# A change to a kernel

A Trainium2 kernel in raw Bass. Each change is traced through the code before it is run; then its result is given, and at the end why.

## The inputs

From the reference program:

~~~python
D_MODEL = 1024
BATCH = 1
SEQ = 256
DEPTH = 2
N_MIXERS = 2
N_GLA_LAYERS = (DEPTH + 1) // 2
N_SB_LAYERS = DEPTH // 2
D_FF = 2816
EPS = 1e-6
GLA_HEADS = 4
GLA_DK = D_MODEL // 2
GLA_DV = D_MODEL
GLA_HK = GLA_DK // GLA_HEADS
GLA_HV = GLA_DV // GLA_HEADS
GLA_GATE_RANK = 16
GLA_GATE_TAU = 16.0
GLA_CHUNK = 64
GLA_IN_COLS = GLA_DK + GLA_DK + GLA_DV + GLA_DV + GLA_GATE_RANK
SB_HEADS = 16
SB_HD = D_MODEL // SB_HEADS
SB_QBLOCK = 128
SB_IN_COLS = 3 * D_MODEL
DEPTH_2 = 1
D_MIX = D_MODEL
D_CONV = D_MIX // 2
D_ATTN = D_MIX - D_CONV
CONV_WIDTH = 3
CONV_GROUPS = 8
HEAD_DIM = 64
V_DIM = 2 * HEAD_DIM
N_HEADS = D_ATTN // V_DIM
Q_WIDTH = N_HEADS * 2 * HEAD_DIM
D_IN = 3 * D_CONV + 2 * Q_WIDTH + N_HEADS * V_DIM
Q_BLOCK = 128
N_EXPERT_GROUPS = 4
EXPERTS_PER_GROUP = 8
TOP_K = 2
D_EXPERT = D_MODEL // 2
_drawn_inputs = setup_inputs
def setup_inputs(seed=0):
    out = dict(first_inputs(seed))
    for name, value in second_inputs(seed + 1).items():
        if name != "x":
            out[name + "_2"] = value
    return out
def setup_inputs(seed=0):
    import zlib
    import numpy as np
    out = dict(_drawn_inputs(seed))
    spreads = {}
    factors = {'conv_out_g_2': 12.511,
     'q_norm_g_2': 4.094,
     'k_norm_g_2': 4.936,
     'lambda_k2_2': 3.907,
     'attn_subln_g_2': 13.408,
     'lambda_q1_2': 2.948,
     'ffn_norm_g_2': 5.352}
    for name, (base, spread) in spreads.items():
        noise = np.random.default_rng([zlib.crc32(name.encode()), seed]).standard_normal(out[name].shape)
        drawn = base * np.exp(spread * noise) if base else spread * noise
        out[name] = __import__('jax').numpy.asarray(drawn.astype(out[name].dtype))
    for name, factor in factors.items():
        out[name] = (out[name] * factor).astype(out[name].dtype)
    return out
~~~

## The kernel

This version passes the check below. Parts that the changes do not touch are left out, as marked.

~~~python
from contextlib import ExitStack
import numpy as np
import concourse.bass as bass
from concourse import mybir
F32 = mybir.dt.float32
F32R = mybir.dt.float32r
I32 = mybir.dt.int32
U32 = mybir.dt.uint32
ALU = mybir.AluOpType
ACT = mybir.ActivationFunctionType
AX = mybir.AxisListType.X
P = 128
TOKENS = 256
TT = TOKENS // P
D = 1024
KD = D // P
EPS = 1e-6
BANK = 512
# ... lines 19 to 22 left out
N_CHUNKS = D_FF // CHUNK
FFN_PIECES = 3 * N_CHUNKS
IN_CHUNKS = 6
# ... lines 26 to 30 left out
GLA_COLS = IN_CHUNKS * BANK + GLA_RANK
# ... lines 32 to 37 left out
DA_HEADS, DA_HD, DA_V = 4, 64, 128
D_CONV = 512
# ... lines 40 to 42 left out
NEG = -1e30
GROUPS, PER_GROUP, EXPERTS = 4, 8, 32
# ... lines 45 to 55 left out
FIRST_PIECE = {}
# ... lines 57 to 62 left out
def build(nc, t, out):
    ctx = ExitStack()
    with ctx:
# ... lines 66 to 85 left out
        proj = sb("proj", [P, TT, GLA_COLS])
# ... lines 87 to 93 left out
        rstd = sb("rstd", [P, TT])
# ... lines 95 to 115 left out
            def take(self, n):
                self.at += n
                assert self.at <= SCRATCH, self.at
                return scratch[:, self.at - n:self.at]
        psum = ctx.enter_context(nc.psum_tensor("psum", [P, 8, BANK], F32))
        def banks(a, n=1):
            return psum[:, a:a + n, :].rearrange("p b n -> p (b n)")
# ... lines 123 to 133 left out
        pool_step, dve_step, act_step = sem("pool_step"), sem("dve_step"), sem("act_step")
# ... lines 135 to 138 left out
        x_half, x6_ready, squares, rstd_ready, h_ready = (sem(n) for n in ("x_half", "x6_ready", "squares", "rstd_ready",
# ... lines 140 to 145 left out
        in_first, in_copied = sem("in_first"), [sem("in_copied0"), sem("in_copied1")]
        g = {n: sem("gla_" + n) for n in ("rank", "rank_sb", "rankT", "rankT_sb", "z", "z_read", "ln", "qkT", "q_sb",
                                          "k_sb", "diff", "decay", "scaled", "scores", "kept", "out", "sq", "silu", "summed", "roots")}
        s = {n: sem("sb_" + n) for n in ("consts", "qT", "kT", "q_sb", "k_sb", "z", "masked", "ln", "sp", "sums", "w")}
        m = {n: sem("mix_" + n) for n in ("cleared", "lam", "lam_exp", "sq", "sum", "root", "qk", "qkT", "qk_sb", "dots", "bias",
                                          "exp", "a", "aT", "aT_sb", "u", "shifted", "conv", "out")}
# ... lines 152 to 158 stand in the diff
        ffns = [(t[f"ffn{1 + i % 2}_w_gate"][i // 2], t[f"ffn{1 + i % 2}_w_up"][i // 2],
                 t[f"ffn{1 + i % 2}_w_down"][i // 2]) for i in range(4)]
        gain_rows = [t["mix_norm"], t["ffn2_norm"], t["attn_norm_g_2"], t["ffn_norm_g_2"]]
# ... lines 162 to 174 left out
        def piece_loads(sp, p, r, parts):
            if p >= RING or not isinstance(r, int):
                sp.wait_ge(split, p - RING + 1 + scales_with(r, 3))
            for dst, src in parts:
                sp.dma_start(dst, src).then_inc(landed_of(p, r)[0], 16)
        def round_piece(act, p, r=0):
# ... lines 181 to 183 left out
            act.activation(high[:, p % RING, :], raw_of(p), ACT.Copy).then_inc(rounded, 1)
        def split_piece(dve, p, r=0):
            dve.wait_ge(rounded, p + 1 + scales_with(r, 3))
            dve.tensor_tensor(low[:, p % RING, :], raw_of(p), high[:, p % RING, :].bitcast(F32),
                              ALU.subtract).then_inc(split, 1)
# ... lines 189 to 192 left out
        def gate_up_parts(p, w_gate, w_up, half, col):
            dst = raw_of(p).rearrange("p (k n) -> p k n", k=4)
# ... lines 195 to 197 left out
        def down_parts(p, w_down, row):
            dst = raw_of(p).rearrange("p (k n) -> p k n", k=2)
            src = w_down[bass.ds(row, 2 * P), :].rearrange("(k p) n -> p k n", p=P)
            return [(dst[:, i, :], src[:, i, :]) for i in range(2)]
        def in_parts(p, w, half, n, name):
            if name == "sb_in" and n < SB_QK_CHUNKS:
                dst = raw_of(p).rearrange("p (k n) -> p k n", k=4)
# ... lines 205 to 207 left out
            dst = raw_of(p).rearrange("p (k n) -> p k n", k=4)
# ... lines 209 to 266 left out
        def root_act(act, k, tt=1):
# ... lines 268 to 270 left out
        def rstd_dve(dve, k, tt=1):
# ... lines 272 to 274 left out
        def have_rstd(eng, k, tt=1):
            eng.wait_ge(rstd_ready, root_no(k, tt) + 1)
# ... lines 277 to 279 left out
        def normed_x(dve, k, tt):
            dve.wait_ge(gain_loaded, 32)
            have_rstd(dve, k, tt)
            wait_x(dve, k, tt, 1)
            to = x if k == 6 else h
            dve.scalar_tensor_tensor(to[:, tt, :], x[:, tt, :], rstd[:, tt:tt + 1], gain[:, 0 if k == 6 else 1, :], ALU.mult,
                                     ALU.mult).then_inc(x6_ready if k == 6 else h_ready, 1)
# ... lines 287 to 415 left out
        def down_tile(pe, p, tt, start=False):
# ... lines 417 to 426 left out
        AS = N_CHUNKS + 1
# ... lines 428 to 561 left out
        IN_ORDER = ["gla_in", "sb_in", "mix_in"]
# ... lines 563 to 911 left out
        OUT_BANK = [7, 4, 5, 6]
# ... lines 913 to 928 left out
        def sb_pe(pe):
# ... lines 930 to 963 left out
            def outs(j):
                pe.wait_ge(s["w"], SB_UNITS if j else 2)
                for c in in_copied:
                    pe.wait_ge(c, done + (5 if j < 2 else 6))
                dst = banks(OUT_BANK[j])
                for i in range(2):
                    u = 2 * j + i
                    w = by_head(sw[u])
                    for late in range(2):
                        for a in range(UNIT):
                            v = proj[:, late, SB_V + (UNIT * u + a) * SB_HD:SB_V + (UNIT * u + a + 1) * SB_HD]
                            at = i * TOKENS
                            to = dst[a * SB_HD:(a + 1) * SB_HD, at + late * P:at + TOKENS]
                            src = w[:, a, TOKENS:HEAD_COLS] if late else w[:, a, 0:TOKENS]
                            ins = pe.matmul(to, v, src, start=i == 0 and not late, stop=bool(late), skip_group_check=True)
                ins.then_inc(turned, 1)
# ... lines 980 to 1001 left out
        def sb_act(act, step):
            b, done = FIRST_PIECE["sb_in"], IN_CHUNKS * IN_ORDER.index("sb_in")
# ... lines 1004 to 1017 left out
            for n in range(IN_CHUNKS):
# ... lines 1019 to 1029 left out
                act.activation(proj[:, 0, n * BANK:(n + 1) * BANK], banks((2 * n) % 3), ACT.Copy,
                               scale=rstd[:, 0:1]).then_inc(in_copied[0], 1)
# ... lines 1032 to 1039 left out
        def sb_dve(dve, step):
            b, done = FIRST_PIECE["sb_in"], IN_CHUNKS * IN_ORDER.index("sb_in")
# ... lines 1042 to 1082 left out
        HEAD = 3 * P
        mexp = [area.take(2 * HEAD) for _ in range(2)]
        ma = [area.take(HEAD) for _ in range(2)]
        maT = [area.take(HEAD) for _ in range(DA_HEADS)]
        shifted = [area.take(TT * D_CONV) for _ in range(2)]
        conv_w = area.take(CONV_W * D_CONV)
        conv_gain = area.take(D_CONV)
        params = levels[:, :, :].rearrange("p a n -> p (a n)")
        sub_gain, lam_in = params[:, 128:256], params[:, 256:512]
        XC, BG, CG, QK, VV = 0, D_CONV, 2 * D_CONV, 3 * D_CONV, 5 * D_CONV
# ... lines 1093 to 1103 left out
        def both(off, n):
            return proj[:, :, off:off + n]
        def by_tile(v):
            return v.rearrange("p (a n) -> p a n", a=TT)
        def dot_banks(hd):
            return 3 + 2 * (hd % 2)
        CONV_BANK, ATTN_BANK = [4, 6], [5, 7]
        def mix_pe(pe):
            done = IN_CHUNKS * IN_ORDER.index("mix_in")
# ... lines 1113 to 1115 left out
            def dots(hd):
# ... lines 1117 to 1120 left out
                for c in range(2):
                    rows, dst = slice(DA_HD * c, DA_HD * (c + 1)), banks(dot_banks(hd) + c)
                    pe.matmul(dst[:, 0:P], mqT[rows, at:at + P], mkT[rows, at:at + P], start=True, stop=False,
                              skip_group_check=True)
                for c in range(2):
                    rows, dst = slice(DA_HD * c, DA_HD * (c + 1)), banks(dot_banks(hd) + c)
# ... lines 1127 to 1155 left out
                    turn_a(3)
            def turn_half(tt, j):
                dst = banks((ATTN_BANK if j else CONV_BANK)[tt])
# ... lines 1159 to 1185 stand in the diff
                products(0, 1)
                products(1, 0)
                for tt in range(TT):
                    pe.wait_ge(h_ready, H_AT["mix"] + 2 + tt)
# ... lines 1190 to 1193 left out
        def mix_act(act, step):
            b, done = FIRST_PIECE["mix_in"], IN_CHUNKS * IN_ORDER.index("mix_in")
            def copies(n):
                act.wait_ge(in_first, done + n + 1)
                act.activation(proj[:, 0, columns("mix_in", n)], banks((2 * n) % 3), ACT.Copy,
                               scale=rstd[:, 0:1]).then_inc(in_copied[0], 1)
                act.wait_ge(used, b + 2 * n + 2)
                act.activation(proj[:, 1, columns("mix_in", n)], banks((2 * n + 1) % 3), ACT.Copy,
                               scale=rstd[:, 1:2]).then_inc(in_copied[1], 1)
            def qk_root(i):
                for c in in_copied:
                    act.wait_ge(c, done + i + 1)
                if i:
                    act.wait_ge(m["sum"], i)
                act.activation(by_tile(square[:, :]), both(QK + i * D_CONV, D_CONV), ACT.Square).then_inc(m["sq"], 1)
# ... lines 1209 to 1211 left out
            def turned_qk(i):
# ... lines 1213 to 1215 left out
                act.activation((mqT, mkT)[i], banks(3 + 2 * i, 2), ACT.Copy, scale=(q_gain, k_gain)[i]).then_inc(m["qk_sb"], 1)
# ... lines 1217 to 1226 left out
            def turned_a(hd):
                act.wait_ge(m["aT"], hd + 1)
                act.activation(maT[hd], TURN_X[:, 0:HEAD], ACT.Copy).then_inc(m["aT_sb"], 1)
            def piece(i):
                round_piece(act, b + i)
            def conv_root_act():
                act.wait_ge(m["conv"], 1)
                act.activation(both(XC, D_CONV), both(CG, D_CONV), ACT.Square).then_inc(m["sq"], 1)
                act.wait_ge(m["sum"], 3)
                act.activation(conv_root, conv_sum, ACT.Sqrt, scale=8.0 / D_CONV, bias=eps[:, :]).then_inc(m["root"], 1)
            def high_half(tt, j, number):
                act.wait_ge(turned, 4 * MIX_TURN + number)
                act.activation(turn_bank(hT_high, tt, j), banks((ATTN_BANK if j else CONV_BANK)[tt]).rearrange(
                    "p (k n) -> p k n", n=P), ACT.Copy).then_inc(turn_high, 1)
# ... lines 1241 to 1255 left out
            act.activation(lam[:, 2:4], lam[:, 0:2], ACT.Exp).then_inc(m["lam_exp"], 1)
# ... lines 1257 to 1265 left out
            piece(11)
            copies(4)
            piece(12)
# ... lines 1269 to 1276 stand in the diff
            for tt in range(TT):
                act.wait_ge(m["out"], tt + 1)
                act.activation(square[:, tt * D_CONV:(tt + 1) * D_CONV], banks(ATTN_BANK[tt]), ACT.Square).then_inc(m["sq"], 1)
                act.wait_ge(m["sum"], tt + 4)
                act.activation(out_stat(tt, "root"), out_stat(tt, "sum"), ACT.Sqrt, scale=1.0 / DA_V,
# ... lines 1282 to 1286 left out
        def mix_dve(dve, step):
            b, done = FIRST_PIECE["mix_in"], IN_CHUNKS * IN_ORDER.index("mix_in")
            def piece(i):
                split_piece(dve, b + i)
            def prepare():
# ... lines 1292 to 1295 left out
                dve.tensor_reduce(lam[:, 0:2], lam_in[:, 0:128].rearrange("p (a n) -> p a n", n=DA_HD), AX,
                                  ALU.add).then_inc(m["lam"], 1)
            def qk_norm(i):
                dve.wait_ge(m["sq"], i + 1)
                sums = stat[:, 16 * i:16 * i + 16]
                dve.tensor_reduce(sums, square[:, :].rearrange("p (a n) -> p a n", n=DA_HD), AX, ALU.add).then_inc(m["sum"], 1)
# ... lines 1302 to 1307 left out
            def scores(hd):
                bank = dot_banks(hd)
                top = head_stat(hd, "top")
# ... lines 1311 to 1315 left out
                dve.tensor_scalar(head_stat(hd, "bias"), top, -1.0, None, ALU.mult).then_inc(m["bias"], 1)
            def weights(hd):
# ... lines 1318 to 1324 left out
                parts = ((0, 0, P), (1, P, HEAD))
# ... lines 1326 to 1329 left out
                for tt, lo, hi in parts:
                    second = mexp[hd % 2][:, HEAD + lo:HEAD + hi]
                    ins = dve.scalar_tensor_tensor(ma[hd % 2][:, lo:hi], mexp[hd % 2][:, lo:hi], inverse[:, 2 * tt:2 * tt + 1],
                                                   second, ALU.mult, ALU.add)
# ... lines 1334 to 1342 stand in the diff
                step(dve.tensor_tensor(by_tile(shifted[1]), by_tile(shifted[1]), weight(0), ALU.mult))
                step(dve.tensor_tensor(acc, acc, by_tile(shifted[0]), ALU.add))
                step(dve.tensor_tensor(acc, acc, by_tile(shifted[1]), ALU.add))
                for c in in_copied:
# ... lines 1347 to 1362 stand in the diff
                    "p (k n) -> p k n", n=P), turn_bank(hT_high, tt, j).bitcast(F32), ALU.subtract).then_inc(turn_low, 1)
            piece(2)
            prepare()
            piece(3)
            piece(4)
# ... lines 1368 to 1380 left out
            for c in in_copied:
                dve.wait_ge(c, done + 4)
            scores(2)
            dve.tensor_tensor(both(XC, D_CONV), both(XC, D_CONV), both(CG, D_CONV), ALU.mult).then_inc(m["u"], 1)
            piece(10)
            scores(3)
# ... lines 1387 to 1400 stand in the diff
                                  square[:, tt * D_CONV:(tt + 1) * D_CONV].rearrange("p (a n) -> p a n", n=DA_V), AX,
                                  ALU.add).then_inc(m["sum"], 1)
                dve.wait_ge(m["root"], tt + 4)
                step(dve.reciprocal(out_stat(tt, "inverse"), out_stat(tt, "root")))
                for hd in range(DA_HEADS):
# ... lines 1406 to 1409 left out
                ins.then_inc(h_ready, 1)
# ... lines 1411 to 1414 left out
        def mix_pool(pool, step):
            pool.wait_ge(x_half, half_no(5, 1, 1) + 1)
            pool.memset(shifted[0][0:1, 0:D_CONV], 0.0)
            pool.memset(shifted[1][0:2, 0:D_CONV], 0.0).then_inc(m["cleared"], 1)
# ... lines 1419 to 1421 left out
            for dst, src in loads:
                pool.dma_start(dst, src.partition_broadcast(P)).then_inc(mix_loaded, 16)
# ... lines 1424 to 1427 left out
        def mix_conv_pool(pool, step):
            pool.wait_ge(m["u"], 1)
            for rows in (slice(0, EVEN_ROWS), slice(EVEN_ROWS, P)):
                for i in range(2):
                    n = i + 1
                    stop = min(rows.stop, P - n)
                    pool.dma_start(by_tile(shifted[i])[rows.start + n:stop + n, :, :],
                                   both(XC, D_CONV)[rows.start:stop, :, :]).then_inc(m["shifted"], 16)
            for i in range(2):
                n = i + 1
                for r in range(n):
                    pool.dma_start(shifted[i][r:r + 1, D_CONV:2 * D_CONV],
                                   proj[P - n + r:P - n + r + 1, 0, XC:XC + D_CONV]).then_inc(m["shifted"], 16)
        pa = route_tables[:, :]
        taken = [0]
        def take(n, dt=F32):
            taken[0] += n
            assert taken[0] <= 2 * KD * TOKENS
            v = pa[:, taken[0] - n:taken[0]]
# ... lines 1447 to 1457 stand in the diff
        counts, tiles_of = take(3 * EXPERTS), take(3 * EXPERTS)
        count, rank = counts[:, 0:EXPERTS], counts[:, EXPERTS:]
        over, tile_no = tiles_of[:, 0:EXPERTS], tiles_of[:, EXPERTS:]
        over_to, over_from, tile_base = take(EXPERTS), take(EXPERTS), take(EXPERTS)
        place_in, item = take(TT * EXPERTS), take(TT * EXPERTS)
        chosen = take(2 * TT * EXPERTS)
        item_of, place_of = take(2 * TT), take(2 * TT)
        from_slot, first_slot, too_far = take(2 * TT), take(2 * TT), take(2 * TT)
# ... lines 1466 to 1472 stand in the diff
        batch_x = area.take(KD * P).rearrange("p (k n) -> p k n", n=P)
# ... lines 1474 to 1480 stand in the diff
        SPREAD_Y = [banks(2, 2), banks(4, 2)]
        ITEM_GU, ITEM_AT = banks(6)[:, 0:2 * P], banks(6)[:, 2 * P:3 * P]
        ITEM_Y, SPREAD = banks(7)[:, 0:2 * P], banks(7)[:, 2 * P:4 * P]
        QUARTER = D // TILES
        PER_BATCH = 3 * TILES
        def k_of(v, k):
            return v[:, k * TT:(k + 1) * TT]
# ... lines 1488 to 1551 stand in the diff
            step(dve.tensor_scalar(share[:, 0:TT], gap_exp, 1.0, None, ALU.add))
            step(dve.reciprocal(share[:, 0:TT], share[:, 0:TT]))
# ... lines 1554 to 1569 stand in the diff
            step(dve.tensor_scalar(over, over, 0.0, None, ALU.max))
            step(dve.tensor_tensor_scan(over_to, ones[:, 0:EXPERTS], over, 0.0, ALU.mult, ALU.add))
            step(dve.tensor_tensor(over_from, over_to, over, ALU.subtract))
            dve.scalar_tensor_tensor(place_in, tile_no, -float(SLOTS), rank, ALU.mult, ALU.add)
            step(dve.tensor_tensor(tile_base, over_from, iota[:, 0:EXPERTS], ALU.subtract))
# ... lines 1575 to 1596 left out
            for i in range(extra):
                ins = dve.tensor_scalar(batch_over[:, i:i + 1], over_to[:, EXPERTS - 1:EXPERTS], TILES * i + 0.5, None, ALU.is_gt)
            step(ins)
            step(dve.tensor_reduce(plan_f[:, 0:1], batch_over[:, 0:extra], AX, ALU.add))
            step(dve.tensor_scalar(plan_f[:, 0:1], plan_f[:, 0:1], BASE_BATCHES - 1.0, None, ALU.add))
            dve.tensor_copy(plan, plan_f).then_inc(e["plan"], 1)
# ... lines 1603 to 1625 stand in the diff
                for k in range(4 * half, 4 * half + 4):
                    tok = slice(tt * P, (tt + 1) * P)
                    pe.matmul(ROUTE[:, tt * 2 * n:(tt + 1) * 2 * n], hT_high[:, k, tok],
                              router_parts[:, k, :, :].rearrange("p i n -> p (i n)"), start=tt == 0 and k == 0, stop=False,
                              skip_group_check=True)
                    ins = pe.matmul(ROUTE[:, tt * 2 * n:tt * 2 * n + n], hT_low[:, k, tok], router_high[:, k, :],
                                    start=False, stop=False, skip_group_check=True)
                if half == 1 and tt == 1:
                    ins.then_inc(e["logits"], 1)
            first_products(pe, 8, products)
            pe.wait_ge(e["picked"], 1)
            a = [takes_any[:, tt * EXPERTS:(tt + 1) * EXPERTS] for tt in range(TT)]
# ... lines 1638 to 1644 stand in the diff
            eng.wait_ge(e["plan"], 1)
            return eng.value_load(plan[0:1, 0:1], min_val=BASE_BATCHES - 1, max_val=MAX_BATCHES - 1)
# ... lines 1647 to 1658 left out
        def at(b, per, k):
            return b * per + k if isinstance(b, int) else b[0] * per + (b[1] * per + k)
        def pair_parts(i, b, expert):
            if i % 3 == 2:
                dst = pair(i, b).rearrange("p (c n) -> p c n", n=D)
# ... lines 1664 to 1666 left out
            dst = pair(i, b).rearrange("p (w n) -> p w n", w=2)
            return [(dst[:, j, :], experts[j][expert].rearrange("(p k) n -> p k n", k=KD)[:, rows, :].rearrange(
                "p k n -> p (k n)")) for j in range(2)]
        def pair_load(sp, i, b, expert):
            for dst, src in pair_parts(i, b, expert):
                sp.dma_start(dst, src).then_inc(landed_on(i, b), 16)
        def moe_sp(sp):
            sp.wait_ge(h_ready, H_AT["n8"])
# ... lines 1675 to 1707 left out
        def moe_pe(pe):
            route_pe(pe)
            def turn_batch(b):
                pe.wait_ge(e["picks"], at(b, 1, 1))
                for k in range(KD):
                    for tt in range(TT):
                        ins = pe.matmul(BATCH_X[:, k * P:(k + 1) * P],
# ... lines 1715 to 1728 stand in the diff
                        kk = 4 * half + k
                        for c in range(TILES):
                            out_rows = ITEM_GU[c * SLOTS:(c + 1) * SLOTS, :].rearrange("p (w n) -> p w n", w=2)
                            ins = pe.matmul(out_rows, batch_x[:, kk, j * SLOTS:(j + 1) * SLOTS],
                                            w[:, :, k, c * P:(c + 1) * P], start=kk == 0, stop=kk == KD - 1,
                                            skip_group_check=True)
# ... lines 1735 to 1738 left out
            def down(j, b):
# ... lines 1740 to 1746 left out
                for c in range(TILES):
                    for q in range(TILES):
                        ins = pe.matmul(ITEM_Y[q * SLOTS:(q + 1) * SLOTS, :], item_aT[:, c * SLOTS:(c + 1) * SLOTS],
                                        w[:, c, q * QUARTER:(q + 1) * QUARTER], start=c == 0, stop=c == TILES - 1,
                                        skip_group_check=True)
                ins.then_inc(pair_used, 1)
            def scatter(b):
# ... lines 1754 to 1756 left out
                for tt in range(TT):
                    for c in range(2):
                        ins = pe.matmul(SPREAD_Y[tt][:, c * BANK:(c + 1) * BANK], spread[:, tt * P:(tt + 1) * P],
# ... lines 1760 to 1768 stand in the diff
                    down(j, b)
                    if j == 2:
# ... lines 1771 to 1793 stand in the diff
            def result(j, b):
                act.wait_ge(pair_used, b * PER_BATCH + (3 * j + 3))
                for q in range(2):
                    ins = act.activation(batch_y[j * SLOTS:(j + 1) * SLOTS, q * QUARTER:(q + 1) * QUARTER],
                                         ITEM_Y[q * SLOTS:(q + 1) * SLOTS, :], ACT.Copy)
# ... lines 1799 to 1807 left out
        def moe_dve(dve, step):
# ... lines 1809 to 1825 left out
            with dve.Fori(0, n + 1) as b:
# ... lines 1827 to 1831 left out
                for tt in range(TT):
                    dve.wait_ge(e["scattered"], b * TT + (tt + 1))
                    dve.tensor_tensor(x[:, tt, :], SPREAD_Y[tt], x[:, tt, :], ALU.add).then_inc(e["added"], 1)
# ... lines 1835 to 1837 left out
        def _(sp):
# ... lines 1839 to 1852 left out
            for tt in range(TT):
                sp.wait_ge(e["added"], n * TT + (tt + 1))
# ... lines 1855 to 1857 left out
        def _(pool):
            n_steps = [0]
            def step(ins):
                n_steps[0] += 1
                ins.then_inc(pool_step, 1)
                pool.wait_ge(pool_step, n_steps[0])
# ... lines 1864 to 1877 left out
            for dst, src in ((router[:, :, 0:GROUPS], t["w_router_group_2"]), (router[:, :, GROUPS:], t["w_router_expert_2"])):
                pool.dma_start(dst, src[0].rearrange("(k p) n -> p k n", p=P)).then_inc(small_loaded, 16)
# ... lines 1880 to 1904 left out
            def step(ins):
                n_steps[0] += 1
                ins.then_inc(act_step, 1)
                act.wait_ge(act_step, n_steps[0])
# ... lines 1909 to 1939 left out
            def step(ins):
                n_steps[0] += 1
                ins.then_inc(dve_step, 1)
                dve.wait_ge(dve_step, n_steps[0])
# ... lines 1944 to 2006 left out
~~~

## The check

Each version is built for the chip and then run in the instruction-level simulator with its race detector on. The run must end, and the outputs must be finite and agree with the reference within bounds. A version can fail by a data race, a semaphore race, a deadlock, NaN or inf, wrong values, a read of memory that it has not written, or a refusal by the build. The simulator fills memory that was never written with NaN and refuses most reads of bytes that still belong to an earlier tile.

## Change 1, to the kernel above

~~~diff
--- before.py
+++ after.py
@@ -152,7 +152,7 @@
         e = {n: sem("moe_" + n) for n in ("logits", "gexp_in", "gexp", "picked", "ranks", "slots", "plan", "tables",
                                           "pick_parts", "picks", "x_turned", "x_sb", "gate_up", "silu", "act", "a_turned",
                                           "a_sb", "down", "y_act", "y_dve", "shares_turned", "shares_sb", "scattered",
-                                          "added")}
+                                          "added", "shares")}
         stored_out = sem("stored_out")
         w_in = {"gla_in": t["gla_w_in"][0], "sb_in": t["sb_w_in"][0], "mix_in": t["w_in_2"][0]}
         w_out = {"gla_out": t["gla_w_out"][0], "sb_out": t["sb_w_out"][0], "mix_out": t["w_out_2"][0]}
@@ -1159,27 +1159,26 @@
                 for i in range(4):
                     ins = pe.transpose(dst[:, i * P:(i + 1) * P], h[:, tt, (4 * j + i) * P:(4 * j + i + 1) * P], ident[:, :])
                 ins.then_inc(turned, 1)
-            def outs():
-                for c in in_copied:
-                    pe.wait_ge(c, done + IN_CHUNKS)
+            def outs(tt):
+                pe.wait_ge(in_copied[tt], done + IN_CHUNKS)
                 pe.wait_ge(m["aT_sb"], DA_HEADS)
-                for tt in range(TT):
-                    dst = banks(ATTN_BANK[tt])
-                    for hd in range(DA_HEADS):
-                        a, col = maT[hd], slice(hd * DA_V, (hd + 1) * DA_V)
-                        v0, v1 = (proj[:, i, VV + hd * DA_V:VV + (hd + 1) * DA_V] for i in range(TT))
-                        if tt == 0:
-                            ins = pe.matmul(dst[:, col], a[:, 0:P], v0, start=hd == 0, stop=True, skip_group_check=True)
-                        else:
-                            pe.matmul(dst[:, col], a[:, P:2 * P], v0, start=hd == 0, stop=False, skip_group_check=True)
-                            ins = pe.matmul(dst[:, col], a[:, 2 * P:], v1, start=False, stop=True, skip_group_check=True)
-                    ins.then_inc(m["out"], 1)
+                dst = banks(ATTN_BANK[tt])
+                for hd in range(DA_HEADS):
+                    a, col = maT[hd], slice(hd * DA_V, (hd + 1) * DA_V)
+                    v0, v1 = (proj[:, i, VV + hd * DA_V:VV + (hd + 1) * DA_V] for i in range(TT))
+                    if tt == 0:
+                        ins = pe.matmul(dst[:, col], a[:, 0:P], v0, start=hd == 0, stop=True, skip_group_check=True)
+                    else:
+                        pe.matmul(dst[:, col], a[:, P:2 * P], v0, start=hd == 0, stop=False, skip_group_check=True)
+                        ins = pe.matmul(dst[:, col], a[:, 2 * P:], v1, start=False, stop=True, skip_group_check=True)
+                ins.then_inc(m["out"], 1)
             in_quarters(pe, "mix_in", 7, after)
             def front(products):
+                outs(0)
+                outs(1)
                 pe.wait_ge(h_ready, H_AT["mix"] + 1)
                 for tt in range(TT):
                     turn_half(tt, 0)
-                outs()
                 pe.wait_ge(turn_low, 4 * MIX_TURN + 1)
                 products(0, 0)
                 pe.wait_ge(turn_low, 4 * MIX_TURN + 2)
@@ -1269,8 +1268,8 @@
             turned_a(2)
             turned_a(3)
             piece(13)
+            copies(5)
             conv_root_act()
-            copies(5)
             act.wait_ge(used, b + IN_PIECES)
             for tt in range(TT):
                 high_half(tt, 0, tt + 1)
@@ -1334,9 +1333,11 @@
                 ins.then_inc(m["a"], 1)
             def weight(i):
                 return conv_w[:, i * D_CONV:(i + 1) * D_CONV].rearrange("p (o n) -> p o n", o=1).to_broadcast([P, TT, D_CONV])
+            acc = both(CG, D_CONV)
+            def conv_unshifted():
+                dve.wait_ge(m["u"], 1)
+                dve.tensor_tensor(acc, both(XC, D_CONV), weight(2), ALU.mult)
             def conv():
-                acc = both(CG, D_CONV)
-                dve.tensor_tensor(acc, both(XC, D_CONV), weight(2), ALU.mult)
                 dve.wait_ge(m["shifted"], 7 * 16)
                 dve.wait_ge(m["cleared"], 1)
                 dve.tensor_tensor(by_tile(shifted[0]), by_tile(shifted[0]), weight(1), ALU.mult)
@@ -1347,16 +1348,18 @@
                     dve.wait_ge(c, done + 5)
                 dve.tensor_tensor(acc, acc, both(BG, D_CONV), ALU.mult).then_inc(m["conv"], 1)
             def conv_norm():
+                hc = h[:, :, 0:D_CONV]
+                dve.wait_ge(m["conv"], 1)
+                g_row = conv_gain.rearrange("p (o n) -> p o n", o=1).to_broadcast([P, TT, D_CONV])
+                dve.tensor_tensor(hc, acc, g_row, ALU.mult)
                 dve.wait_ge(m["sq"], 3)
                 dve.tensor_reduce(conv_sum, both(XC, D_CONV).rearrange("p a (b n) -> p a b n", n=D_CONV // 8), AX,
                                   ALU.add).then_inc(m["sum"], 1)
                 dve.wait_ge(m["root"], 3)
                 step(dve.reciprocal(conv_sum, conv_root))
-                v = both(CG, D_CONV).rearrange("p a (b n) -> p a b n", n=D_CONV // 8)
+                v = hc.rearrange("p a (b n) -> p a b n", n=D_CONV // 8)
                 r = conv_sum.rearrange("p (a b o) -> p a b o", a=TT, o=1).to_broadcast([P, TT, 8, D_CONV // 8])
-                step(dve.tensor_tensor(v, v, r, ALU.mult))
-                g_row = conv_gain.rearrange("p (o n) -> p o n", o=1).to_broadcast([P, TT, D_CONV])
-                dve.tensor_tensor(h[:, :, 0:D_CONV], both(CG, D_CONV), g_row, ALU.mult).then_inc(h_ready, 1)
+                dve.tensor_tensor(v, v, r, ALU.mult).then_inc(h_ready, 1)
             def low_half(tt, j, number):
                 dve.wait_ge(turn_high, 4 * MIX_TURN + number)
                 dve.tensor_tensor(turn_bank(hT_low, tt, j), banks((ATTN_BANK if j else CONV_BANK)[tt]).rearrange(
@@ -1387,14 +1390,14 @@
             weights(2)
             weights(3)
             piece(11)
+            conv_unshifted()
             piece(12)
-            dve.wait_ge(m["u"], 1)
             conv()
-            piece(13)
             conv_norm()
             dve.wait_ge(used, b + IN_PIECES)
             for tt in range(TT):
                 low_half(tt, 0, tt + 1)
+            piece(13)
             for tt in range(TT):
                 dve.wait_ge(m["sq"], tt + 4)
                 dve.tensor_reduce(out_stat(tt, "sum"),
@@ -1447,11 +1450,11 @@
             return v if dt is F32 else v.bitcast(dt)
         early = levels[:, :, :].rearrange("p a n -> p (a n)")
         iota, group_pad = early[:, 0:P], early[:, P:P + TT * 8]
-        logits, logits_low = take(TT * (GROUPS + EXPERTS)), take(TT * (GROUPS + EXPERTS))
+        logits = take(TT * (GROUPS + EXPERTS))
         group_top, group_at = take(TT * 8), take(TT * 8, U32)
-        group, group_off = take(TT), take(TT)
+        group, group_other = take(TT), take(TT * GROUPS)
         group_exp, group_gate = take(TT * GROUPS), take(TT)
-        group_hot, group_pick, mine = take(TT * GROUPS), take(TT * EXPERTS), take(TT * PER_GROUP)
+        mine = take(TT * EXPERTS)
         top, top_at, pick = take(TT * 8), take(TT * 8, U32), take(TT * 2)
         gap, gap_exp, share = take(TT), take(TT), take(2 * TT)
         takes, takes_any = take(2 * TT * EXPERTS), take(TT * EXPERTS)
@@ -1466,7 +1469,7 @@
         over_expert, over_test = take(MAX_OVER * EXPERTS), take(MAX_OVER * EXPERTS)
         batch_over = take(4)
         plan_f, plan = take(1 + ITEMS), take(1 + ITEMS, I32)
-        first_hot, second_share = take(TT * P), take(TT * P)
+        hots, weighed = take(2 * TT * P), take(2 * TT * P)
         picks, shares = take(TT * P), take(TT * P)
         area = Area()
         area.take(PAIRS * PAIR - 3 * RING * SLOT)
@@ -1474,7 +1477,7 @@
         batch_y = area.take(D)
         spread = area.take(TOKENS)
         item_gate, item_act, item_aT = area.take(P), area.take(P), area.take(P)
-        ROUTE = banks(0)
+        ROUTE, RANKS = banks(0), banks(2)[:, 0:3 * EXPERTS]
         CNT = 2 * TT * (GROUPS + EXPERTS)
         experts = [t[f"w_exp_{n}_2"].rearrange("o g e k n -> (o g e) k n") for n in ("gate", "up", "down")]
         BATCH_X = banks(0, 2)
@@ -1488,64 +1491,52 @@
         def route_dve(dve, step):
             dve.wait_ge(e["tables"], 1)
             dve.memset(group_pad, -3e38)
-            for tt in range(TT):
-                normed_x(dve, 8, tt)
+            normed_x(dve, 8, 0)
             dve.wait_ge(e["logits"], 1)
             dve.memset(plan_f, 0.0)
             n = GROUPS + EXPERTS
             parts = ROUTE[:, 0:CNT].rearrange("p (a i n) -> p a i n", a=TT, i=2)
-            step(dve.tensor_copy(by_tile(logits_low), parts[:, :, 1, :]))
-            have_rstd(dve, 8)
-            for tt in range(TT):
-                c = slice(tt * n, (tt + 1) * n)
-                ins = dve.tensor_tensor(logits[:, c], parts[:, tt, 0, :], logits_low[:, c], ALU.add)
-            step(ins)
-            for tt in range(TT):
-                c = slice(tt * n, (tt + 1) * n)
-                ins = dve.tensor_scalar(logits[:, c], logits[:, c], rstd[:, tt:tt + 1], None, ALU.mult)
-            step(ins)
             lg = by_tile(logits)
-            step(dve.tensor_copy(by_tile(group_pad)[:, :, 0:GROUPS], lg[:, :, 0:GROUPS]))
+            step(dve.tensor_copy(lg, parts[:, :, 1, :]))
+            step(dve.tensor_tensor(by_tile(group_pad)[:, :, 0:GROUPS], parts[:, :, 0, 0:GROUPS], lg[:, :, 0:GROUPS], ALU.add))
             for tt in range(TT):
                 c = slice(8 * tt, 8 * tt + 8)
                 step(dve.max(group_top[:, c], group_pad[:, c]))
                 ins = dve.max_index(group_at[:, c], group_top[:, c], group_pad[:, c])
             step(ins)
             highest = by_tile(group_top)[:, :, 0:1]
-            dve.tensor_tensor(by_tile(group_exp), lg[:, :, 0:GROUPS], highest.to_broadcast([P, TT, GROUPS]),
-                              ALU.subtract).then_inc(e["gexp_in"], 1)
             step(dve.tensor_copy(group, by_tile(group_at)[:, :, 0]))
-            dve.tensor_scalar(group_off, group, float(PER_GROUP), None, ALU.mult)
-            for tt in range(TT):
-                ins = dve.tensor_scalar(group_hot[:, GROUPS * tt:GROUPS * (tt + 1)], iota[:, 0:GROUPS], group[:, tt:tt + 1],
-                                        None, ALU.is_equal)
+            dve.tensor_tensor(lg[:, :, GROUPS:], parts[:, :, 0, GROUPS:], lg[:, :, GROUPS:], ALU.add)
+            for tt in range(TT):
+                ins = dve.tensor_scalar(group_other[:, GROUPS * tt:GROUPS * (tt + 1)], iota[:, 0:GROUPS], group[:, tt:tt + 1],
+                                        NEG, ALU.not_equal, ALU.mult)
             step(ins)
             for tt in range(TT):
-                hot = group_hot[:, GROUPS * tt:GROUPS * (tt + 1)].rearrange("p (g o) -> p g o", o=1)
-                ins = dve.tensor_tensor(group_pick[:, EXPERTS * tt:EXPERTS * (tt + 1)].rearrange("p (g e) -> p g e", g=GROUPS),
+                other = group_other[:, GROUPS * tt:GROUPS * (tt + 1)].rearrange("p (g o) -> p g o", o=1)
+                ins = dve.tensor_tensor(mine[:, EXPERTS * tt:EXPERTS * (tt + 1)].rearrange("p (g e) -> p g e", g=GROUPS),
                                         lg[:, tt, GROUPS:].rearrange("p (g e) -> p g e", g=GROUPS),
-                                        hot.to_broadcast([P, GROUPS, PER_GROUP]), ALU.mult)
+                                        other.to_broadcast([P, GROUPS, PER_GROUP]), ALU.add)
             step(ins)
-            step(dve.tensor_reduce(by_tile(mine), group_pick.rearrange("p (a g e) -> p a e g", a=TT, g=GROUPS), AX, ALU.add))
             for tt in range(TT):
                 c = slice(8 * tt, 8 * tt + 8)
-                step(dve.max(top[:, c], mine[:, c]))
-                ins = dve.max_index(top_at[:, c], top[:, c], mine[:, c])
+                v = mine[:, EXPERTS * tt:EXPERTS * (tt + 1)]
+                step(dve.max(top[:, c], v))
+                ins = dve.max_index(top_at[:, c], top[:, c], v)
             step(ins)
             step(dve.tensor_copy(pick.rearrange("p (k a) -> p a k", k=2), by_tile(top_at)[:, :, 0:2]))
-            dve.tensor_tensor(gap, by_tile(top)[:, :, 1], by_tile(top)[:, :, 0], ALU.subtract).then_inc(e["gexp_in"], 1)
-            for k in range(2):
-                ins = dve.tensor_tensor(k_of(pick, k), k_of(pick, k), group_off, ALU.add)
-            step(ins)
-            for k in range(2):
-                for tt in range(TT):
-                    q = k * TT + tt
-                    ins = dve.tensor_scalar(takes[:, q * EXPERTS:(q + 1) * EXPERTS], iota[:, 0:EXPERTS], pick[:, q:q + 1], None,
-                                            ALU.is_equal)
-            step(ins)
+            def of_choices(v, n):
+                return v.rearrange("p (q o) -> p q o", o=1).to_broadcast([P, 2 * TT, n])
+            def for_choices(v, n):
+                return v.rearrange("p (o n) -> p o n", o=1).to_broadcast([P, 2 * TT, n])
+            step(dve.tensor_tensor(takes.rearrange("p (q n) -> p q n", n=EXPERTS), for_choices(iota[:, 0:EXPERTS], EXPERTS),
+                                   of_choices(pick, EXPERTS), ALU.is_equal))
             half = TT * EXPERTS
             dve.tensor_tensor(takes_any, takes[:, 0:half], takes[:, half:], ALU.add).then_inc(e["picked"], 1)
+            dve.tensor_tensor(by_tile(group_exp), by_tile(group_pad)[:, :, 0:GROUPS],
+                              highest.to_broadcast([P, TT, GROUPS]), ALU.subtract).then_inc(e["gexp_in"], 1)
+            dve.tensor_tensor(gap, by_tile(top)[:, :, 1], by_tile(top)[:, :, 0], ALU.subtract).then_inc(e["gexp_in"], 1)
             dve.tensor_scalar(first_slot, pick, float(SLOTS), None, ALU.mult)
+            normed_x(dve, 8, 1)
             dve.wait_ge(e["gexp"], 2)
             step(dve.tensor_reduce(group_gate, by_tile(group_exp), AX, ALU.add))
             dve.reciprocal(group_gate, group_gate)
@@ -1554,16 +1545,16 @@
             step(dve.tensor_tensor(share[:, 0:TT], share[:, 0:TT], group_gate, ALU.mult))
             step(dve.tensor_tensor(share[:, TT:], share[:, 0:TT], gap_exp, ALU.mult))
             dve.wait_ge(e["ranks"], 1)
-            step(dve.tensor_copy(counts, ROUTE[:, CNT:CNT + 3 * EXPERTS]))
             def at_choice(table, to):
                 step(dve.tensor_tensor(chosen.rearrange("p (k n) -> p k n", k=2), takes.rearrange("p (k n) -> p k n", k=2),
                                        table.rearrange("p (o n) -> p o n", o=1).to_broadcast([P, 2, half]), ALU.mult))
                 step(dve.tensor_reduce(to, chosen.rearrange("p (q n) -> p q n", n=EXPERTS), AX, ALU.add))
-            at_choice(rank, place_of)
+            at_choice(RANKS[:, EXPERTS:], place_of)
             dve.tensor_tensor(first_slot, first_slot, place_of, ALU.add)
             step(dve.tensor_scalar(too_far, place_of, SLOTS - 0.5, float(P * SLOTS), ALU.is_gt, ALU.mult))
             step(dve.tensor_tensor(from_slot, first_slot, too_far, ALU.add))
             picks_of(dve, 0)
+            step(dve.tensor_copy(counts, RANKS))
             step(dve.tensor_scalar(count, count, -1.0, None, ALU.add))
             step(dve.tensor_scalar(tiles_of, counts, 1.0 / SLOTS, (1.0 - SLOTS) / (2 * SLOTS), ALU.mult, ALU.add))
             step(dve.tensor_scalar(tiles_of, tiles_of, TO_NEAREST, TO_NEAREST, ALU.add, ALU.subtract))
@@ -1603,23 +1594,21 @@
         def picks_of(dve, i):
             if not isinstance(i, int):
                 dve.tensor_scalar(from_slot, from_slot, -float(P), None, ALU.add).then_inc(e["pick_parts"], 1)
-                dve.wait_ge(e["pick_parts"], i * 2)
-                dve.wait_ge(e["x_turned"], i)
+                dve.wait_ge(e["pick_parts"], i * 3)
+                dve.wait_ge(e["x_turned"], i * 2)
+            def four(v):
+                return v.rearrange("p (q n) -> p q n", n=P)
+            def each(v):
+                return v.rearrange("p (q o) -> p q o", o=1).to_broadcast([P, 2 * TT, P])
+            dve.tensor_tensor(four(hots), iota.rearrange("p (o n) -> p o n", o=1).to_broadcast([P, 2 * TT, P]), each(from_slot),
+                              ALU.is_equal).then_inc(e["pick_parts"], 1)
+            dve.wait_ge(e["pick_parts"], i * 3 + 1)
+            dve.tensor_tensor(picks, hots[:, 0:TT * P], hots[:, TT * P:], ALU.add).then_inc(e["picks"], 1)
+            dve.tensor_tensor(four(weighed), four(hots), each(share), ALU.mult).then_inc(e["pick_parts"], 1)
+            dve.wait_ge(e["pick_parts"], i * 3 + 2)
+            if not isinstance(i, int):
                 dve.wait_ge(e["shares_turned"], i)
-            for tt in range(TT):
-                c = slice(tt * P, (tt + 1) * P)
-                dve.tensor_scalar(first_hot[:, c], iota, from_slot[:, tt:tt + 1], None, ALU.is_equal)
-                ins = dve.tensor_scalar(second_share[:, c], iota, from_slot[:, TT + tt:TT + tt + 1],
-                                        share[:, TT + tt:TT + tt + 1], ALU.is_equal, ALU.mult)
-            ins.then_inc(e["pick_parts"], 1)
-            dve.wait_ge(e["pick_parts"], i * 2 + 1)
-            for tt in range(TT):
-                c = slice(tt * P, (tt + 1) * P)
-                dve.scalar_tensor_tensor(picks[:, c], iota, from_slot[:, TT + tt:TT + tt + 1], first_hot[:, c],
-                                         ALU.is_equal, ALU.add)
-                ins = dve.scalar_tensor_tensor(shares[:, c], first_hot[:, c], share[:, tt:tt + 1], second_share[:, c],
-                                               ALU.mult, ALU.add)
-            ins.then_inc(e["picks"], 1)
+            dve.tensor_tensor(shares, weighed[:, 0:TT * P], weighed[:, TT * P:], ALU.add).then_inc(e["shares"], 1)
         def route_pe(pe):
             n = GROUPS + EXPERTS
             def products(half, tt):
@@ -1638,7 +1627,7 @@
             for c, terms in enumerate((((ones[:, 0:P], a[0]), (ones[:, 0:P], a[1])), ((strict[:, :], a[0]),),
                                        ((ones[:, 0:P], a[0]), (strict[:, :], a[1])))):
                 for i, (lhs, rhs) in enumerate(terms):
-                    ins = pe.matmul(ROUTE[:, CNT + c * EXPERTS:CNT + (c + 1) * EXPERTS], lhs, rhs, start=c == 0 and i == 0,
+                    ins = pe.matmul(RANKS[:, c * EXPERTS:(c + 1) * EXPERTS], lhs, rhs, start=c == 0 and i == 0,
                                     stop=i == len(terms) - 1, skip_group_check=True)
             ins.then_inc(e["ranks"], 1)
         def last_batch(eng):
@@ -1715,14 +1704,18 @@
                                         h[:, tt, :].rearrange("p (n k) -> p k n", k=KD)[:, k, :],
                                         picks[:, tt * P:(tt + 1) * P], start=tt == 0, stop=tt == TT - 1,
                                         skip_group_check=True)
-                ins.then_inc(e["x_turned"], 1)
-            def turn_shares():
+                    if k % 4 == 3:
+                        ins.then_inc(e["x_turned"], 1)
+            def turn_shares(b):
+                pe.wait_ge(e["shares"], at(b, 1, 1))
                 for tt in range(TT):
                     ins = pe.transpose(SPREAD[:, tt * P:(tt + 1) * P], shares[:, tt * P:(tt + 1) * P], ident[:, :])
                 ins.then_inc(e["shares_turned"], 1)
             def gate_up(j, b):
                 for half in range(2):
                     i = 3 * j + half
+                    if j == 0:
+                        pe.wait_ge(e["x_sb"], at(b, 2, half + 1))
                     pair_there(pe, i, b)
                     w = pair(i, b).rearrange("p (w k n) -> p w k n", w=2, k=4)
                     for k in range(4):
@@ -1760,9 +1753,10 @@
                                         batch_y[:, c * BANK:(c + 1) * BANK], start=True, stop=True, skip_group_check=True)
                     ins.then_inc(e["scattered"], 1)
             def batch(b, following):
-                pe.wait_ge(e["x_sb"], at(b, 1, 1))
                 for j in range(TILES):
                     gate_up(j, b)
+                    if isinstance(b, int) and j == 0:
+                        turn_shares(b)
                     if j == 1:
                         turn_batch(following)
                     turn_inner(j, b)
@@ -1771,23 +1765,30 @@
                         pe.wait_ge(e["y_act"], at(b, TILES, 3))
                         pe.wait_ge(e["y_dve"], at(b, TILES, 3))
                         pe.wait_ge(e["shares_sb"], at(b, 1, 1))
-                        turn_shares()
+                        turn_shares(following)
                 scatter(b)
             pe.wait_ge(h_ready, H_AT["n8"] + TT)
             turn_batch(0)
-            turn_shares()
             batch(0, 1)
             n = last_batch(pe)
             with pe.Fori(0, n) as c:
                 batch((c, 1), (c, 2))
         def moe_act(act):
+            have_rstd(act, 8)
             act.wait_ge(e["gexp_in"], 1)
-            act.activation(group_exp, group_exp, ACT.Exp).then_inc(e["gexp"], 1)
+            for tt in range(TT):
+                c = slice(GROUPS * tt, GROUPS * (tt + 1))
+                ins = act.activation(group_exp[:, c], group_exp[:, c], ACT.Exp, scale=rstd[:, tt:tt + 1])
+            ins.then_inc(e["gexp"], 1)
             act.wait_ge(e["gexp_in"], 2)
-            act.activation(gap_exp, gap, ACT.Exp).then_inc(e["gexp"], 1)
+            for tt in range(TT):
+                ins = act.activation(gap_exp[:, tt:tt + 1], gap[:, tt:tt + 1], ACT.Exp, scale=rstd[:, tt:tt + 1])
+            ins.then_inc(e["gexp"], 1)
             def rows(i):
-                act.wait_ge(e["x_turned"], i + 1)
-                act.activation(batch_x.rearrange("p k n -> p (k n)"), BATCH_X, ACT.Copy).then_inc(e["x_sb"], 1)
+                for half in range(2):
+                    c = slice(half * BANK, (half + 1) * BANK)
+                    act.wait_ge(e["x_turned"], i * 2 + (half + 1))
+                    act.activation(batch_x.rearrange("p k n -> p (k n)")[:, c], BATCH_X[:, c], ACT.Copy).then_inc(e["x_sb"], 1)
             def silu(j, b):
                 act.wait_ge(pair_used, b * PER_BATCH + (3 * j + 2))
                 act.activation(item_gate, ITEM_GU[:, 0:P], ACT.Silu).then_inc(e["silu"], 1)
~~~

### Trace

1. Diff in order.
- `e` gains `"shares"`.
- `mix_pe`: `outs(tt)` waits per tile and moves ahead of the `h_ready` wait. Banks 5 and 7.
- `mix_act`: `copies(5)` before `conv_root_act()`.
- `mix_dve`: `conv_unshifted` is split out. `conv_norm` multiplies the gain into `h` first. `piece(13)` moves after the low halves.
- Tables: `logits_low`, `group_off`, `group_hot`, `group_pick`, `first_hot` and `second_share` go; `group_other`, a wider `mine`, `hots` and `weighed` come.
- Rank counts move from bank 0 to `RANKS` in bank 2.
- `route_dve`: unscaled logits, an additive mask, one-shot `takes`, `normed_x(8, 1)` later, `counts` copied after `picks_of(dve, 0)`.
- `picks_of`: three `pick_parts` per batch, `x_turned` two per batch, `shares` signalled separately.
- `moe_pe` and `moe_act`: halves for `x_turned` and `x_sb`, a moved `turn_shares`, exponentials scaled by `rstd`.

2. Does `outs(0)` read unwritten V columns? It reads only `v0` = `proj[:, 0, ...]`, covered by `in_copied[0]` at `done + 6`. `outs(1)` also reads `v1`, and by then PE has waited on both counters. V is covered.

3. Who still reads banks 5 and 7 now that the `h_ready` wait no longer precedes `outs`? Dots of heads 1 and 3 use banks 5 and 6. The exponential of head 3 feeds `ma`, then the turn, then `turned_a(3)`, so `m["aT_sb"]` at 4 follows those reads. The location of `TURN_X` is not printed; its last printed reader is `turned_a(3)` itself, which raises the same counter.

4. Can the new order deadlock? ACT `copies(5)` needs `used` at b+12. PE reaches that with input pieces 10 and 11, which DVE splits before `conv_unshifted()`. PE then runs `outs` (needs `copies(5)` and `aT_sb`) and waits for `h_ready`. DVE `conv()` needs `in_copied` at `done + 5`, given by `copies(4)`; `conv_norm` needs `sq` 3 and `root` 3, from `conv_root_act`, which runs after `copies(5)`. No cycle. Piece 13 is split after `low_half(1, 0, 2)`, which needs both `turn_half` calls, and these stand before `products(0, 0)`. Nothing waits backwards.

5. `conv_unshifted` writes `acc` (CG) after `m["u"]` 1, so the product that reads CG has finished. The pool's DMAs read XC only, and seven of them (4 + 1 + 2) match `7 * 16`. ACT overwrites XC only after `m["conv"]`, and the DVE reads of XC precede that. `weight(2)` is read one `piece(12)` earlier, and that piece waits only on `rounded`. The wait on `mix_loaded` is in lines left out.

6. `conv_norm`: `hc = acc * g_row` follows `wait_ge(m["conv"], 1)`, so `acc` is complete. The last product reads `hc`; between them `step(dve.reciprocal(...))` waits for a later instruction of the strict FIFO DVE queue. Algebra: (acc·g)·r equals (acc·r)·g. ACT and DVE both only read CG here. The earlier `h` write comes after `in_copied` at `done + 5`.

7. Table space, in fp32 words. Before `over_expert`: 72+32+2+8+8+2+64+32+4+4+4+128+64 = 424; then 192+96+128+128+8+12 = 564, giving 988. Adding `batch_over` 4, `hots` and `weighed` 1024, `picks` and `shares` 512 gives 2528. The limit is 4096, leaving 1568 for `MAX_OVER * 64` and `2 * (1 + ITEMS)`. Those constants are not printed; 16 and 48 would give 1122, which fits.

8. Routing order. The first write to the take area, `plan_f`, follows `e["logits"]`. `lg` receives the low part with `step`; `group_pad` takes PSUM plus SBUF, one PSUM input. The expert part of `lg` is closed by the `step(ins)` after `group_other`. Mask: `(iota != group) * NEG` is -1e30 or minus zero, so the own group's eight experts are exactly the top eight and the index is global. Removing `group_off` is therefore right. `rstd` is positive, so unscaled order is unchanged.

9. Exponentials: exp(rstd·(l−max)) equals the earlier value. ACT reads `rstd` after `have_rstd(act, 8)`, whose default is `tt=1`. `gexp_in` goes 1, 2 and `gexp` 1, 2; DVE waits for 2. `normed_x(dve, 8, 1)` comes before PE needs it, since PE's rank products need only `picked`, raised earlier.

10. Does `RANKS` meet another user of bank 2? Earlier users finish before x is complete and DVE signals `picked`; the exact banks of the previous projection are not printed. The first start clears the bank's bits; the later groups use disjoint columns and overwrite. Next user: `scatter(0)` on `banks(2, 2)`. The `counts` copy precedes `picks_of` for batch 1, and `turn_batch(1)` at j = 1 waits for `picks` 2 before `scatter(0)`. Ordered. `turn_batch(0)` writes banks 0 and 1 while DVE may read `RANKS` in bank 2: different banks. `at_choice(RANKS[:, EXPERTS:])` has 64 columns and one PSUM input, legal.

11. `picks_of` counts. Batch 0: `pick_parts` 1, 2. Batch 1: `from_slot` makes 3 (wait 3), `hots` 4 (wait 4), `weighed` 5 (wait 5). Batch 2: 6, 7, 8. `x_turned` at 2i before `picks` is overwritten; two increments per turn match. `shares_turned` at i before `shares` is overwritten. Layout q = k·TT + tt agrees in `from_slot`, `share` and `hots`; each sum covers k = 0 and 1. `hots` is rewritten only after the previous `weighed` was waited for, and the earlier `picks` add precedes that in the queue.

12. PE side. `gate_up(0)` waits `x_sb` 1 then 2; for (c, 1) it is 2c+3 and 2c+4; `rows` yields two each. `turn_batch(1)` overwrites banks 0 and 1 after PE has waited `x_sb` 2. `k % 4 == 3` ends each bank, so ACT reads bank 0 while PE writes bank 1.

13. `turn_shares(0)` now follows `gate_up(0, 0)`. Could its reader block that gate? The reader of `SPREAD` is in omitted lines; a copy placed after `rows(0)` is safe, one before it would hang. In later batches the turn for b+1 stands at j = 2, waits `shares` at b+2 ((c, 2) gives c+3), and `shares_sb` guards it. DVE `picks_of` for batch 1 needs `shares_turned` 1, which PE gives without DVE help. Bank 7's `ITEM_Y` is untouched until `down(0, 0)`; whether that write can meet the copy of `SPREAD` also rests on the hidden position.

14. Weighing: no printed line gives a failure. The riskiest new access is PE's write of bank 2 in `scatter(0)` against the late `counts` copy, closed by `pe.wait_ge(e["picks"], at(b, 1, 1))` in `turn_batch(1)`. Remaining doubt is the hidden copy of `SPREAD` and the hidden table constants. The forecast is a pass.

Verdict before the run: it passes the check (chance of passing: 81 in 100).

### Result

The version passed the check. It also gave the right result on a Trainium2 chip.

## Why change 1 passed

A near version failed with a data race:

~~~text
PsumBankConflict: PSUM bank conflict (core 0): DVE READ(psum) and the earlier Activation READ(psum) both use PSUM bank 0, partitions 0-31, and nothing orders them: the earlier instruction is Activation instruction #624 and engine DVE is only synchronized with Activation instructions through #623.
Prior Instruction I-1784 : ACT Activation wait:S[moe_ranks]>=1 out=[dt.float32@route_tables_50_set+424:[[4096, 128], [1, 96]]] in=[dt.float32@psum_set+144:[[4096, 128], [1, 96]], 0, 1, 0] func=ActivationFunctionType.Copy  update:S[moe_counted]++1
[cut]
~~~

From that version to this one:

~~~diff
--- before.py
+++ after.py
@@ -153,5 +153,5 @@
                                           "pick_parts", "picks", "x_turned", "x_sb", "gate_up", "silu", "act", "a_turned",
                                           "a_sb", "down", "y_act", "y_dve", "shares_turned", "shares_sb", "scattered",
-                                          "added", "counted", "shares")}
+                                          "added", "shares")}
         stored_out = sem("stored_out")
         w_in = {"gla_in": t["gla_w_in"][0], "sb_in": t["sb_w_in"][0], "mix_in": t["w_in_2"][0]}
@@ -1478,5 +1478,5 @@
         spread = area.take(TOKENS)
         item_gate, item_act, item_aT = area.take(P), area.take(P), area.take(P)
-        ROUTE = banks(0)
+        ROUTE, RANKS = banks(0), banks(2)[:, 0:3 * EXPERTS]
         CNT = 2 * TT * (GROUPS + EXPERTS)
         experts = [t[f"w_exp_{n}_2"].rearrange("o g e k n -> (o g e) k n") for n in ("gate", "up", "down")]
@@ -1550,10 +1550,10 @@
                                        table.rearrange("p (o n) -> p o n", o=1).to_broadcast([P, 2, half]), ALU.mult))
                 step(dve.tensor_reduce(to, chosen.rearrange("p (q n) -> p q n", n=EXPERTS), AX, ALU.add))
-            at_choice(ROUTE[:, CNT + EXPERTS:CNT + 3 * EXPERTS], place_of)
+            at_choice(RANKS[:, EXPERTS:], place_of)
             dve.tensor_tensor(first_slot, first_slot, place_of, ALU.add)
             step(dve.tensor_scalar(too_far, place_of, SLOTS - 0.5, float(P * SLOTS), ALU.is_gt, ALU.mult))
             step(dve.tensor_tensor(from_slot, first_slot, too_far, ALU.add))
             picks_of(dve, 0)
-            dve.wait_ge(e["counted"], 1)
+            step(dve.tensor_copy(counts, RANKS))
             step(dve.tensor_scalar(count, count, -1.0, None, ALU.add))
             step(dve.tensor_scalar(tiles_of, counts, 1.0 / SLOTS, (1.0 - SLOTS) / (2 * SLOTS), ALU.mult, ALU.add))
@@ -1628,5 +1628,5 @@
                                        ((ones[:, 0:P], a[0]), (strict[:, :], a[1])))):
                 for i, (lhs, rhs) in enumerate(terms):
-                    ins = pe.matmul(ROUTE[:, CNT + c * EXPERTS:CNT + (c + 1) * EXPERTS], lhs, rhs, start=c == 0 and i == 0,
+                    ins = pe.matmul(RANKS[:, c * EXPERTS:(c + 1) * EXPERTS], lhs, rhs, start=c == 0 and i == 0,
                                     stop=i == len(terms) - 1, skip_group_check=True)
             ins.then_inc(e["ranks"], 1)
@@ -1769,5 +1769,4 @@
                 scatter(b)
             pe.wait_ge(h_ready, H_AT["n8"] + TT)
-            pe.wait_ge(e["counted"], 1)
             turn_batch(0)
             batch(0, 1)
@@ -1786,6 +1785,4 @@
                 ins = act.activation(gap_exp[:, tt:tt + 1], gap[:, tt:tt + 1], ACT.Exp, scale=rstd[:, tt:tt + 1])
             ins.then_inc(e["gexp"], 1)
-            act.wait_ge(e["ranks"], 1)
-            act.activation(counts, ROUTE[:, CNT:CNT + 3 * EXPERTS], ACT.Copy).then_inc(e["counted"], 1)
             def rows(i):
                 for half in range(2):
~~~

The delicate place is the rank counts in PSUM. After `ranks` reaches 1, DVE reads them in `at_choice(RANKS[:, EXPERTS:], place_of)` and again in `step(dve.tensor_copy(counts, RANKS))`. Both reads are on the DVE queue, so no second engine reads that bank.

The near version put the counts in `ROUTE`, bank 0, at column `CNT` = 144, and let ACT copy 96 columns after `act.wait_ge(e["ranks"], 1)`. The message shows that copy: `psum_set+144`, `[1, 96]`, `wait:S[moe_ranks]>=1`. DVE passed its own `ranks` wait and read the same bank with nothing ordering the two; `counted` was awaited only after `picks_of(dve, 0)`. The DVE instruction is cut from the message; it is likely the multiply in the first `at_choice`. The PSUM page gives the deciding rule: two engines on one bank and quadrant collide, reads against reads included.

The late DVE copy stays safe because `RANKS` is in bank 2 while `turn_batch(0)`, released by `picks` 1, writes `BATCH_X`, banks 0 and 1. The next printed writer of bank 2 is `scatter(0)`. It follows `pe.wait_ge(e["picks"], at(b, 1, 1))` for batch 1, and DVE raises `picks` to 2 only after the copy.

The trace in hindsight. The forecast was right. Step 10 decided it: it separates the banks and orders `scatter(0)` behind `picks` 2.

Step 13 has false words: "which PE gives without DVE help". `turn_shares(0)` first runs `pe.wait_ge(e["shares"], at(b, 1, 1))`, that is `shares` 1, which DVE raises at the end of `picks_of(dve, 0)`. That comes before DVE's batch 1, so there is still no cycle.

The table sums recount to 424, 988 and 2528; the message's `route_tables_50_set+424` for `counts` agrees with the first.

Steps 3, 5, 7, 10 and 13 rest partly on left-out lines: the place of `TURN_X`, the `mix_loaded` wait, the table constants, earlier bank 2 users and the copy of `SPREAD`. The passing run settles these doubts for the simulator, and the chip gave the right result.

To carry over. When a PSUM read moves to another engine or later in its queue, list every engine that touches that bank after the producing semaphore, reads included. Then find the wait that orders each pair, and the one before the bank's next writer.
